# A change to a kernel

A Trainium2 kernel in raw Bass. Each change is traced through the code before it is run; then its result is given, and at the end why.

## The inputs

From the reference program:

~~~python
D_MODEL = 1024
BATCH = 1
SEQ = 256
DEPTH = 1
N_MIXERS = 4
NORM_EPS = 1e-6
NEG_INF = -1e30
F32 = jnp.float32
MOBA_HEADS = 16
MOBA_HEAD_DIM = D_MODEL // MOBA_HEADS
MOBA_BLOCK = 256
MOBA_TOPK = 3
MOBA_Q_CHUNK = 16
RWKV_HEAD_DIM = 64
RWKV_HEADS = D_MODEL // RWKV_HEAD_DIM
RWKV_DECAY_LORA = 64
RWKV_AAA_LORA = 64
RWKV_GATE_LORA = 160
RWKV_GN_EPS = 64e-5
RWKV_N_MIX = 6
SSD_D_INNER = 2 * D_MODEL
SSD_HEAD_DIM = 64
SSD_HEADS = SSD_D_INNER // SSD_HEAD_DIM
SSD_GROUPS = 4
SSD_STATE = 128
SSD_CONV = 4
SSD_CHUNK = 128
SSD_CONV_DIM = SSD_D_INNER + 2 * SSD_GROUPS * SSD_STATE
SSD_IN_DIM = SSD_D_INNER + SSD_CONV_DIM + SSD_HEADS
SSD_NORM_EPS = 1e-5
CONF_KERNEL = 31
CONF_LN_EPS = 1e-5
D_FF = 2816
FFN_CONV = 3
HEAD_DIM = 64
N_SB_HEADS = 8
N_FOX_HEADS = 8
SB_WIDTH = N_SB_HEADS * HEAD_DIM
FOX_WIDTH = N_FOX_HEADS * HEAD_DIM
MIX_WIDTH = SB_WIDTH + FOX_WIDTH
IN_WIDTH = 3 * SB_WIDTH + 3 * FOX_WIDTH + N_FOX_HEADS
BLOCK_Q = 128
N_MOD = 9
EPS = 1e-6
def setup_inputs(seed=0):
    out = dict(first_inputs(seed))
    for name, value in second_inputs(seed + 1).items():
        if name != "x":
            out[name + "_2"] = value
    return out
def setup_inputs(seed=0):
    import zlib
    import numpy as np
    out = dict(_drawn_inputs(seed))
    spreads = {}
    factors = {'norm_mix': 6.647,
     'norm_ffn': 3.605,
     'ffn_conv_b': 6.878,
     'b_mod_2': 3.667,
     'g_ffn1_2': 6.365,
     'g_mix_2': 4.587,
     'g_q_2': 8.0,
     'g_k_2': 8.0,
     'g_ffn2_2': 7.975}
    for name, (base, spread) in spreads.items():
        noise = np.random.default_rng([zlib.crc32(name.encode()), seed]).standard_normal(out[name].shape)
        drawn = base * np.exp(spread * noise) if base else spread * noise
        out[name] = jnp.asarray(drawn.astype(out[name].dtype))
    for name, factor in factors.items():
        out[name] = (out[name] * factor).astype(out[name].dtype)
    return out
~~~

## The kernel

This version passes the check below. Parts that the changes do not touch are left out, as marked.

~~~python
from contextlib import ExitStack
import numpy as np
import concourse.bass as bass
from concourse import mybir
ALU = mybir.AluOpType
ACT = mybir.ActivationFunctionType
F32 = mybir.dt.float32
F32R = mybir.dt.float32r
BF16 = mybir.dt.bfloat16
AX_X = mybir.AxisListType.X
P = 128
S = 256
D = 1024
KD = D // P
FF = 2816
KF = FF // P
C = 256
KS = 8
SA = S + 2
# ... lines 20 to 22 left out
VEC = ("norm_mix", "norm_ffn", "norm_final", "g_ffn1_2", "g_mix_2", "g_ffn2_2", "b_mod_2")
VC = {name: 8 * i for i, name in enumerate(VEC)}
LAST_AGE = 4
LAG = 1
RAW = 3
# ... lines 28 to 33 stand in the diff
FFN_OF = {"up1": 0, "down1": 0, "up2": 1, "down2": 1, "up4": 2, "down4": 2}
NEXT_NORM = {"o1": "up1", "down1": "up2", "down2": "qkv3", "o3": "up4"}
def slab_table(a):
    def slabs_of(tag, w, k_tiles, cols, width=C):
        found = []
        for c0 in cols:
# ... lines 40 to 53 left out
    up, down, w_in = a["ffn_w_up"][0], a["ffn_w_down"][0], a["w_in_2"][0]
    allc = range(0, D, C)
    phases = [
# ... lines 57 to 62 left out
        ("qkv3", slabs_of("f", w_in, KD, [2976], 104)
         + slabs_of("qkv", w_in, KD, [0, 512, 1024, 1536, 2048, 2560, 256, 768, 1280, 1792, 2304, 2816])),
        ("o3", o_slabs(a["w_o_2"][0])),
        ("up4", pairs(("g", "u"), (a["w2_gate_2"][0], a["w2_up_2"][0]), KD, range(0, FF, C))),
        ("down4", slabs_of("down", a["w2_down_2"][0], KF, allc)),
# ... lines 68 to 77 stand in the diff
class Steps:
    def __init__(self):
        self.list, self.place, self.count = [], {}, {}
    def put(self, kind, *key):
        n = self.count.get(kind, 0) + 1
        self.count[kind] = n
        self.place[(kind,) + key] = n
        self.list.append((kind,) + key)
    def nth(self, kind, *key):
        return self.place[(kind,) + key]
class Plan:
    def __init__(self, slabs):
        self.slabs = slabs
        self.st = st = Steps()
        self.chunk_done = {}
        self.groups = []
        self.heads = []
# ... lines 95 to 100 stand in the diff
        todo, offered, rounded = [], {}, []
        def offer(i, k_end=None):
            if i >= len(slabs):
# ... lines 104 to 140 left out
        def mod_step():
            u = mod["u"]
            c, kt = divmod(u, 8)
# ... lines 144 to 187 left out
        def attend():
# ... lines 189 to 199 left out
            for head in old:
                advance(*head)
# ... lines 202 to 207 stand in the diff
            ph, tag, c0 = self.groups[g]
            if tag == "qkv":
                st.put("evict", g, 0)
                base = qkv_base(ph, c0)
                if ph == "qkv3" and (4 <= base < 8 or 12 <= base < 16):
# ... lines 213 to 235 left out
            else:
                st.put("evict", g, 0)
                if ph == "down4":
                    for n in (c0 // P, c0 // P + 1):
# ... lines 240 to 245 stand in the diff
                    st.put("sq", to, c0 // C)
        done = 0
        for i, (ph, tag, c0, k0, nk, last, width, _) in enumerate(slabs):
            first = ph != prev
            prev = ph
# ... lines 251 to 257 stand in the diff
            if tag == "o" and first:
                o_group = group
            g = o_group + c0 // C if tag == "o" else group
# ... lines 261 to 266 stand in the diff
                while tag == "o" and kg not in o_ready:
                    if not flight and not waiting:
                        pend()
                    attend()
                if deferred and kt == 2:
                    st.put("norm", norm)
# ... lines 273 to 279 stand in the diff
                    done += 1
                    self.chunk_done[i, kt // 2] = done
                    offer(i + SPL, kt + 1)
# ... lines 283 to 301 left out
            if tag == "qkv":
                pending.append(("unlock", ph, c0))
            if i + 1 < len(slabs) and slabs[i + 1][0] != ph and ph in NEXT_NORM:
                norm = NEXT_NORM[ph]
# ... lines 306 to 314 stand in the diff
    def wait_ge(self, sem, value):
        if value > 0 and self.seen.get(sem.name, 0) < value:
            self.eng.wait_ge(sem, value)
            self.seen[sem.name] = value
def build_program(nc, a, out):
    with ExitStack() as ctx:
        def sb(name, shape, dt=F32):
            return ctx.enter_context(nc.sbuf_tensor(name, shape, dt))
        def sem(name):
            return ctx.enter_context(nc.semaphore(name))
        banks = [ctx.enter_context(nc.psum_tensor(f"bank{i}", [P, 512], F32)) for i in range(8)]
        raw = sb("raw", [P, RAW, KS, C])
# ... lines 327 to 341 stand in the diff
        identf = sb("identf", [P, P])
        meanf = sb("meanf", [P, P])
# ... lines 344 to 350 left out
        vec = cols[:, 0:P]
# ... lines 352 to 354 left out
        modT = sb("modT", [P, 72])
        msum = sb("msum", [P, 72])
        gcol = sb("gcol", [P, 8])
        hcol = sb("hcol", [P, 8])
        shb = sb("shb", [P, 8, 2])
        bcol = sb("bcol", [P, 4])
        epsc = sb("epsc", [P, 2])
# ... lines 362 to 367 stand in the diff
        Ohi = sb("Ohi", [P, KD, S], F32R)
        Olo = sb("Olo", [P, KD, S], F32R)
        Vn = sb("Vn", [P, 2, D])
        FA = sb("FA", [P, 4, S], F32R)
# ... lines 372 to 384 stand in the diff
        s_x = [sem(f"s_x{q}") for q in range(4)]
        s_first = [sem(f"s_first{q}") for q in range(4)]
        s_raw = [sem(f"s_raw{q}") for q in range(RAW)]
        s_mring = [sem(f"s_mring{q}") for q in range(MR)]
        s_out = [sem(f"s_out{q}") for q in range(4)]
        s_vec, s_rest, s_fmove = sem("s_vec"), sem("s_rest"), sem("s_fmove")
        s_const, s_eps, s_shb0 = sem("s_const"), sem("s_eps"), sem("s_shb0")
        s_whi, s_wlo, s_chunk = sem("s_whi"), sem("s_wlo"), sem("s_chunk")
# ... lines 393 to 398 stand in the diff
        s_gcol0, s_gcol, s_hcol = sem("s_gcol0"), sem("s_gcol"), sem("s_hcol")
        s_xeven, s_xscaled = sem("s_xeven"), sem("s_xscaled")
        s_cond, s_cact, s_msum, s_mod = sem("s_cond"), sem("s_cact"), sem("s_msum"), sem("s_mod")
        s_scaled = sem("s_scaled")
        s_conv0, s_conv1, s_silu, s_h0, s_h1 = (sem(n) for n in ("s_conv0", "s_conv1", "s_silu", "s_h0", "s_h1"))
        s_hhi, s_hlo = sem("s_hhi"), sem("s_hlo")
        s_scores, s_max, s_exp, s_inv, s_scale = (sem(n) for n in ("s_scores", "s_max", "s_exp", "s_inv", "s_scale"))
        s_stick, s_sp, s_lb = sem("s_stick"), sem("s_sp"), sem("s_lb")
        s_tpe, s_tfree, s_w, s_val, s_ohi, s_olo = (sem(n) for n in ("s_tpe", "s_tfree", "s_w", "s_val", "s_ohi", "s_olo"))
        s_lsum, s_vn = sem("s_lsum"), sem("s_vn")
        s_gq, s_qsq, s_qln, s_qr, s_qkn = (sem(n) for n in ("s_gq", "s_qsq", "s_qln", "s_qr", "s_qkn"))
        s_f1, s_f2, s_f3, s_f4, s_fsplit, s_fset = (sem(n) for n in ("s_f1", "s_f2", "s_f3", "s_f4", "s_fsplit", "s_fset"))
        t_use = {step: k for k, step in enumerate(s for s in st.list if s[0] in ("turn", "later", "vturn", "qkn"))}
        soft = {n: k + 1 for k, n in enumerate(m for m, h in enumerate(heads) if h[0] != "sb")}
        stick = {n: k + 1 for k, n in enumerate(m for m, h in enumerate(heads) if h[0] == "sb")}
        sq_parts = [(s[1], s[2], j) for s in st.list if s[0] == "sq" for j in range(2 if s[1] == "up2" else 1)]
        sq_index = {part: k + 1 for k, part in enumerate(sq_parts)}
        acc_index = {part: k + 1 for k, part in enumerate(p for p in sq_parts if p[1] > 0 and p != ("up1", 3, 0))}
# ... lines 417 to 423 stand in the diff
        NORMS = ("qkv1", "up1", "up2", "qkv3", "up4")
        SHIFTED = {"up2": 1, "qkv3": 2, "up4": 3}
        ROOT_OF = {"qkv1": 1, "up1": 2, "up2": 3, "qkv3": 5, "up4": 6}
        SHIFT_OF = {"up2": (0, 1, "g_ffn1_2"), "qkv3": (3, 4, "g_mix_2"), "up4": (6, 7, "g_ffn2_2")}
        GATE_OF = {"down2": (2, 0.5), "o3": (5, 1.0), "down4": (8, 0.5)}
# ... lines 429 to 431 left out
        def chunk_of_group(g):
            i = last_slab[g]
# ... lines 434 to 439 stand in the diff
            return h // 2, 64 * (h % 2)
        block = ctx.enter_context(nc.Block())
        @block.sync
        def _(sp):
            need = Once(sp)
            def load(i):
# ... lines 446 to 448 left out
                if i >= RAW:
                    q = (slabs[i - RAW][4] + 1) // 2 - 1
                    need.wait_ge(s_wlo, nth("lo", i - RAW, q))
# ... lines 452 to 457 left out
            def store(n):
                g = res_group("down4", n)
# ... lines 460 to 466 stand in the diff
                sp.dma_start(raw[:, 0, 2 * q:2 * q + 2, :], slabs[0][7][:, 2 * q:2 * q + 2, :]).then_inc(s_first[q], 16)
            load(1)
# ... lines 469 to 485 left out
            def put(t, value):
                need.wait_ge(s_const, made[0])
                pool.memset(t, value).then_inc(s_const, 1)
                made[0] += 1
# ... lines 490 to 526 left out
        def _(act):
# ... lines 528 to 535 left out
            def silu():
                if table[0] != "silu":
                    act.add_instruction(mybir.InstLoadActFuncSet(
                        name=nc.get_next_instruction_name(), engine=mybir.EngineType.Activation, act_func_set_id=18))
                    table[0] = "silu"
# ... lines 541 to 544 left out
            def weights(i, q):
# ... lines 546 to 550 left out
                need.wait_ge(s_chunk, plan.chunk_done.get((i - SPL, q), 0))
                act.activation(whi[:, i % SPL, k0:k1, 0:width], raw[:, i % RAW, k0:k1, 0:width], ACT.Copy).then_inc(s_whi, 1)
            def x_here(ph, n):
                if ph == "qkv1":
                    need.wait_ge(s_x[n // 2], 16)
                    return
                g = res_group(BEFORE[ph], n)
# ... lines 558 to 564 stand in the diff
                    need.wait_ge(s_vec, 16)
                    g = vec[:, VC["norm_mix"] + n:VC["norm_mix"] + n + 1]
# ... lines 567 to 573 stand in the diff
                x_here(ph, 2 * q)
                if not (ph == "up1" and q == 3):
                    x_here(ph, 2 * q + 1)
                for j in range(2 if ph == "up2" else 1):
# ... lines 578 to 580 left out
                    else:
                        need.wait_ge(s_acc, acc_index["up1", 2, 0] if ph == "up1" and q == 3 else acc_index[ph, q, j] - 1)
                        o = sq[:, :, :]
                    if ph == "up1" and q == 3:
                        act.activation(o[:, 0, :], XT[:, 6, :], ACT.Square)
                        x_here(ph, 7)
                        act.activation(o[:, 1, :], XT[:, 7, :], ACT.Square).then_inc(s_sq, 1)
# ... lines 588 to 600 left out
            def root(o, src, e):
                need.wait_ge(s_root, ln[0])
                act.activation(lnb[:, :], src, ACT.Ln, bias=epsc[:, e:e + 1]).then_inc(s_ln, 1)
                ln[0] += 1
                need.wait_ge(s_ln, ln[0])
                act.activation(o, lnb[:, :], ACT.Exp, scale=-0.5).then_inc(s_root, 1)
            def norm(ph):
# ... lines 608 to 611 left out
                if ph == "up2":
                    root(Rr[:, 0, :], b[:, S:2 * S], 1)
                    root(Rr[:, 1, :], b[:, 0:S], 0)
                else:
# ... lines 616 to 627 stand in the diff
                act.activation(cact[:, :], cact[:, :], ACT.Silu).then_inc(s_cact, 1)
            def evict(g, part):
                ph, tag, c0 = groups[g]
                bk, j = pair_of(g), c0 // C
                if tag == "f":
# ... lines 633 to 638 left out
                    act.activation(y, y, ACT.Exp, scale=-1.0).then_inc(s_f2, 1)
                    need.wait_ge(s_f2, 2)
                    act.activation(y, y, ACT.Ln, bias=1.0).then_inc(s_f2, 1)
                    need.wait_ge(s_f3, 2)
                    act.activation(fr[p, 0, :], F, ACT.Copy).then_inc(s_f4, 1)
# ... lines 644 to 650 stand in the diff
                elif tag in ("cg", "cu"):
                    half, sl = (0, 0) if tag == "cg" else (22, 2)
                    if part == 0:
                        need.wait_ge(s_chunk, chunk_of_group(g))
                        need.wait_ge(s_rest, 16)
                        need.wait_ge(s_h1, conv_g[g] // 2)
                        for i in range(2):
                            c = half + 2 * j + i
# ... lines 659 to 672 stand in the diff
                elif tag == "u" and part == 1:
                    hidden_hi(g)
            def hidden_hi(g):
                ph, tag, c0 = groups[g]
                n = 2 * (c0 // C)
                need.wait_ge(s_h0, pair_g[g])
                act.activation(Hhi[:, n, :], hb[:, 0, :], ACT.Copy).then_inc(s_hhi, 1)
# ... lines 680 to 686 stand in the diff
                i = n % 4
                exp_ln()
                if heads[n][0] == "sb":
# ... lines 690 to 692 left out
                    if n >= 4:
                        need.wait_ge(s_tpe, t_use["turn" if heads[n - 4][0] != "sb" else "later", n - 4] + 1)
                        need.wait_ge(s_w, plan.w_of[n - 4])
                    act.activation(lb, b[:, 0:3 * P], ACT.Abs).then_inc(s_stick, 1)
                    need.wait_ge(s_stick, 3 * k - 2)
                    act.activation(lb, lb, ACT.Exp, scale=-1.0).then_inc(s_stick, 1)
# ... lines 699 to 746 left out
        def _(dve):
# ... lines 748 to 750 left out
            dve.memset(shb[:, :, :], 0.0).then_inc(s_shb0, 1)
            def weights(i, q):
                width, k0, k1 = slabs[i][6], 2 * q, 2 * q + 2
                hi, lo = whi[:, i % SPL, k0:k1, 0:width], wlo[:, i % SPL, k0:k1, 0:width]
                need.wait_ge(s_whi, nth("hi", i, q))
                dve.tensor_tensor(lo, raw[:, i % RAW, k0:k1, 0:width], hi.bitcast(F32), ALU.subtract).then_inc(s_wlo, 1)
# ... lines 757 to 763 stand in the diff
                need.wait_ge(s_vec, 16)
                dve.tensor_tensor(fcol[:, :], vec[:, f0:f0 + 8], vec[:, f0:f0 + 8], ALU.mult).then_inc(s_fcol0, 1)
            def add_squares(ph, q):
                if q == 0 or (ph == "up1" and q == 3):
                    return
                for j in range(2 if ph == "up2" else 1):
                    need.wait_ge(s_sq, sq_index[ph, q, j])
                    need.wait_ge(s_acc, acc_index[ph, q, j] - 1)
# ... lines 772 to 790 stand in the diff
                k = SHIFTED[ph]
                need.wait_ge(s_mod, max(c_shift, c_scale) + 1)
                ins = dve.scalar_tensor_tensor(out=gcol[:, :], in0=modT[:, scv:scv + 8], scalar=1.0, in1=vec[:, g0:g0 + 8],
                                               op0=ALU.add, op1=ALU.mult)
                if ph == "up2":
                    ins.then_inc(s_gcol0, 1)
                    need.wait_ge(s_gcol0, 1)
                    f0 = VC["norm_final"]
                    ins = dve.tensor_tensor(gcol[:, :], gcol[:, :], vec[:, f0:f0 + 8], ALU.mult)
                ins.then_inc(s_gcol, 1)
# ... lines 801 to 807 stand in the diff
                dve.tensor_scalar(hcol[:, :], modT[:, 8 * cs:8 * cs + 8], 1.0, scl, ALU.add, ALU.mult).then_inc(s_hcol, 1)
            def first_columns():
                scale_q()
                norm_columns()
            def scale_q():
                need.wait_ge(s_rest, 16)
                dve.tensor_scalar(gqk[:, 0:4], gqk[:, 0:4], 0.125, None, ALU.mult).then_inc(s_gq, 1)
# ... lines 815 to 820 left out
            def mod_out(c):
                bm = VC["b_mod_2"] + 8 * c
                need.wait_ge(s_msum, 8 * c + 8)
                dve.tensor_tensor(modT[:, 8 * c:8 * c + 8], msum[:, 8 * c:8 * c + 8], vec[:, bm:bm + 8], ALU.add).then_inc(s_mod, 1)
            def scale_x(n):
# ... lines 826 to 831 stand in the diff
                                         op0=ALU.mult, op1=ALU.mult).then_inc(s_xscaled, 1)
# ... lines 833 to 839 stand in the diff
                    scl = 0.125 if c0 < D else 1.0
# ... lines 841 to 846 stand in the diff
                    base = qkv_base(ph, c0)
                    scl = 0.125 if c0 < 512 else 1.0
                    for i in range(2):
                        dve.tensor_tensor(QKV[:, base + i, :], banks[bk[i]][:, 0:S], Rr[:, 0, :], ALU.mult).then_inc(s_scaled, 1)
                    for i in range(2):
                        o = QKV[:, base + i, :]
                        need.wait_ge(s_scaled, 2 * mul_g[g] - 1 + i)
                        ins = dve.tensor_scalar(o, o, banks[bk[i]][:, S:S + 1], scl, ALU.add, ALU.mult)
                    ins.then_inc(s_evicted, 1)
                elif tag == "f":
                    evict_f(g, bk[0])
                elif tag in ("cg", "cu"):
                    half, sl = (0, 0) if tag == "cg" else (22, 2)
                    if part in (1, 2):
                        for i in range(2):
# ... lines 862 to 867 left out
                            ins = dve.scalar_tensor_tensor(
                                out=y[:, part:S], in0=banks[bk[i]][:, 0:S - part], scalar=cvec[:, 2 - part, c:c + 1],
                                in1=y[:, part:S], op0=ALU.mult, op1=ALU.add)
                            if part == 1:
                                ins.then_inc(s_conv1, 1)
# ... lines 873 to 879 stand in the diff
                            ins = dve.tensor_tensor(hb[:, i, :], ca[:, 2 + i, :], ca[:, i, :], ALU.mult)
                            if i == 0:
                                ins.then_inc(s_h0, 1)
                            else:
# ... lines 884 to 889 stand in the diff
                        dve.tensor_tensor(ca[:, i, :], banks[bk[i]][:, 0:S], Rr[:, 0, :], ALU.mult).then_inc(s_scaled, 1)
                    need.wait_ge(s_silu, 2 * silu_g[g] - 2)
# ... lines 892 to 897 stand in the diff
                        for i in range(2):
                            dve.tensor_tensor(ca[:, 2 + i, :], banks[bk[i]][:, 0:S], Rr[:, 0, :], ALU.mult).then_inc(s_scaled, 1)
                    elif part == 1:
                        need.wait_ge(s_hlo, 2 * pair_g[g] - 2)
                        for i in range(2):
                            need.wait_ge(s_scaled, 2 * mul_g[g] - 1 + i)
                            need.wait_ge(s_silu, 2 * silu_g[g - 1] - 1 + i)
                            ins = dve.scalar_tensor_tensor(out=hb[:, i, :], in0=ca[:, 2 + i, :], scalar=banks[bk[i]][:, S:S + 1],
                                                           in1=ca[:, i, :], op0=ALU.add, op1=ALU.mult)
                            if i == 0:
                                ins.then_inc(s_h0, 1)
                            else:
                                ins.then_inc(s_evicted, 1)
                    else:
                        hidden_lo(g)
                else:
# ... lines 914 to 916 left out
                    for i in range(2):
                        n = c0 // P + i
                        x, b = XT[:, n, :], banks[bk[i]]
                        if ph == "o1":
                            need.wait_ge(s_x[n // 2], 16)
                            need.wait_ge(s_alo, n + 1)
                            need.wait_ge(s_acc, acc_index["qkv1", 3, 0])
                        elif ph == "down1":
                            need.wait_ge(s_latey, n + 1)
# ... lines 926 to 934 stand in the diff
                            ins = dve.tensor_tensor(x, b[:, 0:S], x, ALU.add)
                        else:
                            ins = dve.scalar_tensor_tensor(out=x, in0=b[:, 0:S], scalar=hcol[:, n:n + 1], in1=x,
                                                           op0=ALU.mult, op1=ALU.add)
                        if i == 0:
                            ins.then_inc(s_xeven, 1)
                        else:
                            ins.then_inc(s_evicted, 1)
            def hidden_lo(g):
                n = 2 * (groups[g][2] // C)
                for i in range(2):
                    need.wait_ge(s_hhi, 2 * pair_g[g] - 1 + i)
                    dve.tensor_tensor(Hlo[:, n + i, :], hb[:, i, :], Hhi[:, n + i, :].bitcast(F32), ALU.subtract).then_inc(s_hlo, 1)
            def evict_f(g, b):
# ... lines 949 to 951 left out
                dve.tensor_tensor(x, banks[b][p, 0:S], Rr[p, 0, :], ALU.mult).then_inc(s_f1, 1)
                need.wait_ge(s_f1, 1)
                dve.tensor_scalar(x, x, banks[b][p, S:S + 1], None, ALU.add).then_inc(s_f1, 1)
                need.wait_ge(s_f1, 2)
                need.wait_ge(s_rest, 16)
                dve.tensor_scalar(x, x, bfc[p, 0:1], None, ALU.add).then_inc(s_f1, 1)
                need.wait_ge(s_f2, 3)
                dve.scalar_tensor_tensor(out=x, in0=x, scalar=0.0, in1=y, op0=ALU.min, op1=ALU.subtract).then_inc(s_f3, 1)
                need.wait_ge(s_f3, 1)
# ... lines 961 to 967 stand in the diff
                if heads[n][0] == "sb":
                    return
                b = banks[S_BANKS[n % 2]]
# ... lines 971 to 976 left out
            def scale(n):
# ... lines 978 to 1003 left out
            def qk_norm(base):
                need.wait_ge(s_qr, nth("qkn", base))
                need.wait_ge(s_gq, 1)
                for n in (base, base + 1):
                    q = QKV[:, n, :]
                    gi = n - 4 if n < 8 else n - 8
                    ins = dve.scalar_tensor_tensor(out=q, in0=q, scalar=gqk[:, gi:gi + 1], in1=tmp[:, 2 + n % 2, :],
                                                   op0=ALU.mult, op1=ALU.mult)
                ins.then_inc(s_qkn, 1)
            part_of = {"lo": weights, "ain": a_in, "sq": add_squares, "latey": late_y, "latelo": late_lo, "modul": modulate,
                       "hcol": gates, "gq": first_columns, "mod": mod_dot, "modout": mod_out, "xscale": scale_x, "evict": evict,
                       "scores": peak, "scale": scale, "stsum": stick_sum, "later": later, "values": values, "qkn": qk_norm}
            for step in st.list:
                if step[0] in part_of:
                    part_of[step[0]](*step[1:])
# ... lines 1019 to 1044 stand in the diff
                    m = 104 if tag == "f" else P
                    hi = whi[:, i % SPL, kt, j * P:j * P + m]
                    lo = wlo[:, i % SPL, kt, j * P:j * P + m]
                    o = banks[pair_of(g)[j]][0:m, 0:ncol]
                    pe.matmul(o, hi, xh, start=kg == 0, stop=False)
                    pe.matmul(o, hi, xl, start=False, stop=False)
                    ins = pe.matmul(o, lo, xh, start=False, stop=last and kt == nk - 1)
                if kt % 2 == 1:
                    ins.then_inc(s_chunk, 1)
            def norm(ph):
# ... lines 1055 to 1057 left out
                for j in range(2 if ph == "up2" else 1):
                    need.wait_ge(s_acc, acc_index[ph, 2 if late else 3, j])
                    for t in range(2):
                        ins = pe.matmul(b[:, j * S:(j + 1) * S], meanf[:, :], acc[:, j, t, :], start=t == 0, stop=t == 1 and not late)
                if late:
                    need.wait_ge(s_sq, sq_index[ph, 3, 0])
                    for t in range(2):
                        ins = pe.matmul(b[:, 0:S], meanf[:, :], sq[:, t, :], start=False, stop=t == 1)
                ins.then_inc(s_sums, 1)
            def scores(n):
                kind, ph, h = heads[n]
# ... lines 1069 to 1075 stand in the diff
                elif n >= 2:
                    need.wait_ge(s_lb, stick[n - 2])
                if kind == "sb":
                    for o0, k0, q0, cut in ((0, 0, 0, True), (P, 0, P, False), (S, P, P, True)):
                        ins = pe.matmul(b[:, o0:o0 + P], k[:, k0:k0 + P], q[:, q0:q0 + P], start=True, stop=not cut)
                        if cut:
                            ins = pe.matmul(b[:, o0:o0 + P], identb[:, :], negs[:, :], start=False, stop=True)
                    ins.then_inc(s_scores, 1)
# ... lines 1084 to 1087 left out
                for o0, q0, nk in ((0, 0, P), (P, P, S)):
# ... lines 1089 to 1092 left out
                    ins = pe.matmul(b[:, o0:o0 + nk], identb[:, :], negb[:, 2 * P - nk:2 * P], start=False, stop=True)
                ins.then_inc(s_scores, 1)
            def turn(n):
# ... lines 1096 to 1098 left out
                for j in range(3):
                    ins = pe.transpose(b[:, j * P:(j + 1) * P], p[:, j * P:(j + 1) * P], identf[:, :])
# ... lines 1101 to 1121 left out
            def values(n):
# ... lines 1123 to 1126 left out
                need.wait_ge(s_w, plan.w_of[n])
                need.wait_ge(s_vn, nth("vturn", ph, 16 + f // 2 * 2))
                if h % 2 == 0:
                    need.wait_ge(s_olo, (nth("values", n) - 1) // 2)
                pe.matmul(o[:, 0:P], v0, w[:, 0:P], start=True, stop=True)
                pe.matmul(o[:, P:S], v0, w[:, P:S], start=True, stop=False)
# ... lines 1133 to 1139 stand in the diff
                    for h in range(2):
                        c = h * S + i * P
                        ins = pe.transpose(b[:, c:c + P], QKV[:, tile + i, h * P:(h + 1) * P], identf[:, :])
                ins.then_inc(s_tpe, 1)
            def qk_norm(base):
                need.wait_ge(s_qsq, nth("qkn", base))
# ... lines 1146 to 1183 left out
~~~

## The check

Each version is built for the chip and then run in the instruction-level simulator with its race detector on. The run must end, and the outputs must be finite and agree with the reference within bounds. A version can fail by a data race, a semaphore race, a deadlock, NaN or inf, wrong values, a read of memory that it has not written, or a refusal by the build. The simulator fills memory that was never written with NaN and refuses most reads of bytes that still belong to an earlier tile.

## Change 1, to the kernel above

~~~diff
--- before.py
+++ after.py
@@ -28,6 +28,10 @@
 SPL = 3
 MR = 3
 NMU = 72
+PAD_H = 104
+RAW_GROUPS = {"up2": 4, "qkv3": 3, "up4": 4}
+RAW_OF = {"up2": 0, "qkv3": 1, "up4": 2}
+LATE_OF = {"up1": 0, "up2": 1, "qkv3": 2, "up4": 3}
 S_BANKS = (4, 5)
 NORM_BANK, T_BANK, O_BANK = 4, 6, 7
 NORM_OF = {"qkv1": 0, "up1": 1, "up2": 2, "qkv3": 3, "up4": 4}
@@ -68,10 +72,9 @@
     ]
     return [(ph,) + s for ph, ss in phases for s in ss]
 MOD_STEPS = {
-    "qkv1": lambda i: int(i > 2) + int(i in (4, 7, 10)), "o1": lambda i: 1 + int(i == 12) - int(i == 17), "up1": lambda i: int(i == 30),
-    "down1": lambda i: 2 * int(i < 47), "up2": lambda i: int(i > 56) * (i % 2 + int(i % 8 == 0)),
-    "down2": lambda i: 2 * int(i < 85),
-    "qkv3": lambda i: 0, "o3": lambda i: 0, "up4": lambda i: int(i % 2 == 0), "down4": lambda i: 0}
+    "qkv1": lambda i: int(i > 2) + int(i in (4, 7, 10)), "o1": lambda i: int(i < 17), "up1": lambda i: int(i in (30, 34)),
+    "down1": lambda i: int(i < 51), "up2": lambda i: int(i >= 56) * (1 + int(i % 4 == 0)), "down2": lambda i: int(i < 84),
+    "qkv3": lambda i: int(i in (90, 92, 94, 96)), "o3": lambda i: 0, "up4": lambda i: int(i > 108) * int(i % 2 == 0), "down4": lambda i: 0}
 QKV3_TILE = {0: 0, 512: 8, 1024: 16, 1536: 4, 2048: 12, 2560: 20}
 def qkv_base(ph, c0):
     return c0 // P if ph == "qkv1" else QKV3_TILE[c0 // 512 * 512] + (c0 % 512) // P
@@ -95,6 +98,7 @@
         self.group_of = {}
         self.first_of = {}
         self.w_of = {}
+        self.unnormed = set()
         self.lay()
     def lay(self):
         slabs, st = self.slabs, self.st
@@ -202,6 +206,7 @@
             if waiting:
                 enter()
         group, o_group, prev = 0, 0, None
+        begun, ready = 0, []
         norm = "qkv1"
         deferred = []
         def evict(g):
@@ -240,6 +245,8 @@
                         st.put("out", n)
                 else:
                     to = NEXT_NORM[ph]
+                    if ph == "o3" and c0 == 0:
+                        st.put("modul", to)
                     if to != "up1":
                         for n in (c0 // P, c0 // P + 1):
                             st.put("ain", to, n)
@@ -251,7 +258,7 @@
             if ph == "qkv3" and first:
                 o_ready.clear()
                 v_ready.clear()
-            if first and tag in ("o", "down") and ph not in ("o1", "down4"):
+            if first and ph in ("down1", "down2"):
                 st.put("modul", NEXT_NORM[ph])
             if first and ph in ("down2", "down4", "o3"):
                 st.put("hcol", ph)
@@ -261,6 +268,9 @@
             self.group_of[i] = g
             if first:
                 self.first_of[ph] = i
+                begun = g
+            if ph in RAW_GROUPS and g - begun < RAW_GROUPS[ph]:
+                self.unnormed.add(g)
             fill_through(i)
             for kt in range(nk):
                 kg = k0 + kt
@@ -273,7 +283,16 @@
                     if norm == "up2":
                         scaling.extend(range(KD))
                     evict(deferred.pop())
+                    if ph in RAW_GROUPS:
+                        ready.extend(range(KD))
                 st.put("mm", i, kt)
+                if ready and not deferred and (kt % 2 == 0 or ph == "qkv3") and (i > self.first_of[ph] + 1 or kt > 3):
+                    n = ready.pop(0)
+                    st.put("latey", ph, n)
+                    if n:
+                        st.put("latelo", ph, n - 1)
+                    if n == KD - 1:
+                        st.put("latelo", ph, n)
                 if scaling and kt % 4 == 3 and i > 56:
                     st.put("xscale", scaling.pop(0))
                 if kt % 2 == 1:
@@ -306,9 +325,9 @@
                 if norm == "up1":
                     st.put("norm", norm)
                     for n in range(KD):
-                        st.put("latey", n)
+                        st.put("latey", norm, n)
                         for m in ([n - 1] if n else []) + ([n] if n == KD - 1 else []):
-                            st.put("latelo", m)
+                            st.put("latelo", norm, m)
 class Once:
     def __init__(self, eng):
         self.eng, self.seen = eng, {}
@@ -327,15 +346,18 @@
         whi = sb("whi", [P, SPL, KS, C], F32R)
         wlo = sb("wlo", [P, SPL, KS, C], F32R)
         XT = sb("XT", [P, KD, S])
-        Ahi_flat = sb("Ahi", [P, KD * SA], F32R)
-        Alo_flat = sb("Alo", [P, KD * SA], F32R)
+        sb("pad_a", [P, 48])
+        A = sb("A", [P, KD, 2, S], F32R)
+        Ahi, Alo = A[:, :, 0, :], A[:, :, 1, :]
         with ExitStack() as scope:
             ca = scope.enter_context(nc.sbuf_tensor("ca", [P, 4, S], F32))
             hb = scope.enter_context(nc.sbuf_tensor("hb", [P, 2, S], F32))
+            B = scope.enter_context(nc.sbuf_tensor("B", [P, KD, 2, SA], F32R))
+        Bhi, Blo = B[:, :, 0, :], B[:, :, 1, :]
         QKV = sb("QKV", [P, 24, S])
         mring = sb("mring", [P, MR, 1024])
         cact = sb("cact", [P, D])
-        Rr = sb("Rr", [P, 3, S])
+        Rr = sb("Rr", [P, 2, S])
         acc = sb("acc", [P, 2, 2, S])
         sq = sb("sq", [P, 2, S])
         tmp = sb("tmp", [P, 4, S])
@@ -362,6 +384,8 @@
         lnb = sb("lnb", [P, S])
         fcol = sb("fcol", [P, 8])
         rs = sb("rs", [P, 4, 4])
+        yb = sb("yb", [P, 4, S])
+        sb("pad_h", [P, PAD_H])
         with ExitStack() as scope:
             Hhi = scope.enter_context(nc.sbuf_tensor("Hhi", [P, KF, S], F32R))
             Hlo = scope.enter_context(nc.sbuf_tensor("Hlo", [P, KF, S], F32R))
@@ -372,13 +396,6 @@
         FB = sb("FB", [P, 4, S], F32R)
         fr = sb("fr", [P, 4, S], F32R)
         W8 = sb("W8", [P, 8, 3 * P])
-        def tiles_of(flat, ph):
-            row = SA if ph in SHIFTED else S
-            return flat[:, 0:KD * row].rearrange("p (k c) -> p k c", c=row)
-        def Ahi(ph):
-            return tiles_of(Ahi_flat, ph)
-        def Alo(ph):
-            return tiles_of(Alo_flat, ph)
         slabs = slab_table(a)
         plan = Plan(slabs)
         st, nth, heads, groups = plan.st, plan.st.nth, plan.heads, plan.groups
@@ -393,6 +410,7 @@
         s_evicted = sem("s_evicted")
         s_ahi, s_alo, s_ashift = sem("s_ahi"), sem("s_alo"), sem("s_ashift")
         s_shcopy, s_shhi = sem("s_shcopy"), sem("s_shhi")
+        s_nhi, s_nlo = sem("s_nhi"), sem("s_nlo")
         s_sq, s_acc, s_sums, s_ln, s_root = sem("s_sq"), sem("s_acc"), sem("s_sums"), sem("s_ln"), sem("s_root")
         s_fcol, s_fcol0 = sem("s_fcol"), sem("s_fcol0")
         s_latey = sem("s_latey")
@@ -417,7 +435,10 @@
         conv_g = {g: k for k, g in enumerate(g for g, x in enumerate(groups) if x[1] in ("cg", "cu"))}
         silu_g = {g: k + 1 for k, g in enumerate(g for g, x in enumerate(groups) if x[1] in ("cg", "g"))}
         pair_g = {g: k + 1 for k, g in enumerate(g for g, x in enumerate(groups) if x[1] in ("cu", "u"))}
-        mul_g = {g: k + 1 for k, g in enumerate(g for g, x in enumerate(groups) if x[1] in ("g", "u") or x[:2] == ("qkv3", "qkv"))}
+        unnormed = plan.unnormed
+        mul_g = {g: k + 1 for k, g in enumerate(g for g, x in enumerate(groups) if g in unnormed and x[1] != "f")}
+        by_silu = {g for g, x in enumerate(groups) if x[1] == "g" and g not in unnormed}
+        nth_evicted = {g: k + 1 for k, g in enumerate(g for g in range(len(groups)) if g not in by_silu)}
         res_g = {g: k + 1 for k, g in enumerate(g for g, x in enumerate(groups) if x[1] in ("o", "down"))}
         last_slab = {g: i for i, g in plan.group_of.items()}
         qkv_group = {(ph, qkv_base(ph, c0) + j): g for g, (ph, tag, c0) in enumerate(groups) if tag == "qkv" for j in range(2)}
@@ -434,6 +455,11 @@
             return plan.chunk_done[i, slabs[i][4] // 2 - 1]
         def res_group(ph, n):
             return next(g for g, x in enumerate(groups) if x[0] == ph and x[1] in ("o", "down") and x[2] // P in (n, n - 1))
+        def emptied(need, g):
+            if g in by_silu:
+                need.wait_ge(s_silu, 2 * silu_g[g])
+            elif g >= 0:
+                need.wait_ge(s_evicted, nth_evicted[g])
         BEFORE = {"up1": "o1", "up2": "down1", "qkv3": "down2", "up4": "o3"}
         def heads_tiles(n):
             kind, ph, h = heads[n]
@@ -460,7 +486,7 @@
                 if n % 2 == 0:
                     need.wait_ge(s_xeven, res_g[g])
                 else:
-                    need.wait_ge(s_evicted, g + 1)
+                    emptied(need, g)
                 sp.dma_start(out[:, n, :], XT[:, n, :]).then_inc(s_out[n // 2], 16)
             for q in range(4):
                 sp.dma_start(XT[:, 2 * q:2 * q + 2, :], a["xT"][:, 2 * q:2 * q + 2, :]).then_inc(s_x[q], 16)
@@ -558,7 +584,7 @@
                 if n % 2 == 0:
                     need.wait_ge(s_xeven, res_g[g])
                 else:
-                    need.wait_ge(s_evicted, g + 1)
+                    emptied(need, g)
             def a_in(ph, n):
                 x_here(ph, n)
                 if ph == "qkv1":
@@ -567,7 +593,8 @@
                 else:
                     need.wait_ge(s_gcol, SHIFTED[ph])
                     g = gcol[:, n:n + 1]
-                act.activation(Ahi(ph)[:, n, 0:S], XT[:, n, :], ACT.Copy, scale=g).then_inc(s_ahi, 1)
+                o = Bhi if ph in RAW_OF else Ahi
+                act.activation(o[:, n, 0:S], XT[:, n, :], ACT.Copy, scale=g).then_inc(s_ahi, 1)
             def squares(ph, q):
                 if q == 0:
                     exp_ln()
@@ -616,12 +643,16 @@
                     root(Rr[:, 0, :], b[:, 0:S], 0)
                 if ph in ("up1", "up2", "up4"):
                     silu()
-            def late_hi(n):
-                need.wait_ge(s_latey, n + 1)
-                act.activation(Ahi("up1")[:, n, 0:S], tmp[:, n % 4, :], ACT.Copy).then_inc(s_ahi, 1)
+            def late_hi(ph, n):
+                need.wait_ge(s_latey, 8 * LATE_OF[ph] + n + 1)
+                if ph == "up1":
+                    act.activation(Ahi[:, n, :], yb[:, n % 4, :], ACT.Copy).then_inc(s_ahi, 1)
+                else:
+                    sh = 8 * SHIFT_OF[ph][0] + n
+                    act.activation(Ahi[:, n, :], yb[:, n % 4, :], ACT.Identity, bias=modT[:, sh:sh + 1]).then_inc(s_nhi, 1)
             def shift_hi(ph):
                 need.wait_ge(s_shcopy, SHIFTED[ph])
-                act.activation(Ahi(ph)[:, :, S:SA], shb[:, :, :], ACT.Copy).then_inc(s_shhi, 1)
+                act.activation(Bhi[:, :, S:SA], shb[:, :, :], ACT.Copy).then_inc(s_shhi, 1)
             def condition():
                 need.wait_ge(s_cond, 16)
                 silu()
@@ -644,7 +675,7 @@
                 elif tag == "qkv":
                     base = qkv_base(ph, c0)
                     if ph == "qkv3" and (4 <= base < 8 or 12 <= base < 16):
-                        need.wait_ge(s_evicted, g + 1)
+                        emptied(need, g)
                         if nth("qkn", base) > 1:
                             need.wait_ge(s_qkn, nth("qkn", base) - 1)
                         act.activation(tmp[:, 0:2, :], QKV[:, base:base + 2, :], ACT.Square).then_inc(s_qsq, 1)
@@ -659,14 +690,20 @@
                             act.activation(ca[:, sl + i, :], banks[bk[i]][:, 0:S], ACT.Identity, bias=cvec[:, 3, c:c + 1],
                                            scale=cvec[:, 2, c:c + 1]).then_inc(s_conv0, 1)
                     elif part == 3 and tag == "cg":
-                        need.wait_ge(s_evicted, g + 1)
+                        emptied(need, g)
                         silu()
                         for i in range(2):
                             act.activation(ca[:, i, :], ca[:, i, :], ACT.Silu).then_inc(s_silu, 1)
                     elif part == 3:
                         hidden_hi(g)
+                elif tag == "g" and g not in unnormed:
+                    need.wait_ge(s_chunk, chunk_of_group(g))
+                    emptied(need, g - 1)
+                    silu()
+                    for i in range(2):
+                        act.activation(ca[:, i, :], banks[bk[i]][:, 0:S], ACT.Silu).then_inc(s_silu, 1)
                 elif tag == "g":
-                    need.wait_ge(s_evicted, g + 1)
+                    emptied(need, g)
                     silu()
                     for i in range(2):
                         act.activation(ca[:, i, :], ca[:, i, :], ACT.Silu, bias=bcol[:, i:i + 1]).then_inc(s_silu, 1)
@@ -680,7 +717,7 @@
                 if tag == "cu":
                     need.wait_ge(s_h1, pair_g[g])
                 else:
-                    need.wait_ge(s_evicted, g + 1)
+                    emptied(need, g)
                 act.activation(Hhi[:, n + 1, :], hb[:, 1, :], ACT.Copy).then_inc(s_hhi, 1)
             def first_pass(n):
                 b = banks[S_BANKS[n % 2]]
@@ -757,7 +794,8 @@
             def a_in(ph, n):
                 g = vec[:, VC["norm_mix"] + n:VC["norm_mix"] + n + 1] if ph == "qkv1" else gcol[:, n:n + 1]
                 need.wait_ge(s_ahi, 8 * NORM_OF[ph] + n + 1)
-                dve.scalar_tensor_tensor(out=Alo(ph)[:, n, 0:S], in0=XT[:, n, :], scalar=g, in1=Ahi(ph)[:, n, 0:S].bitcast(F32),
+                hi, lo = (Bhi, Blo) if ph in RAW_OF else (Ahi, Alo)
+                dve.scalar_tensor_tensor(out=lo[:, n, 0:S], in0=XT[:, n, :], scalar=g, in1=hi[:, n, 0:S].bitcast(F32),
                                          op0=ALU.mult, op1=ALU.subtract).then_inc(s_alo, 1)
             def norm_columns():
                 f0 = VC["norm_final"]
@@ -772,19 +810,32 @@
                     dve.tensor_tensor(acc[:, j, :, :], acc[:, j, :, :], sq[:, :, :], ALU.add).then_inc(s_acc, 1)
             def have_r(ph):
                 need.wait_ge(s_root, ROOT_OF[ph])
-            def late_y(n):
-                have_r("up1")
-                g = res_group("o1", n)
-                need.wait_ge(s_evicted, g + 1)
-                if n >= 4:
-                    need.wait_ge(s_ahi, 8 + n - 3)
-                    need.wait_ge(s_alo, 8 + n - 3)
-                f0 = VC["norm_ffn"] + n
-                dve.scalar_tensor_tensor(out=tmp[:, n % 4, :], in0=XT[:, n, :], scalar=vec[:, f0:f0 + 1], in1=Rr[:, 0, :],
+            def late_y(ph, n):
+                have_r(ph)
+                k = 8 * LATE_OF[ph] + n
+                if ph == "up1":
+                    emptied(need, res_group("o1", n))
+                    if n >= 4:
+                        need.wait_ge(s_ahi, 8 + n - 3)
+                        need.wait_ge(s_alo, 8 + n - 3)
+                    gain = vec[:, VC["norm_ffn"] + n:VC["norm_ffn"] + n + 1]
+                else:
+                    if n >= 4:
+                        need.wait_ge(s_nhi, 8 * RAW_OF[ph] + n - 3)
+                        need.wait_ge(s_nlo, 8 * RAW_OF[ph] + n - 3)
+                    gain = gcol[:, n:n + 1]
+                dve.scalar_tensor_tensor(out=yb[:, n % 4, :], in0=XT[:, n, :], scalar=gain, in1=Rr[:, 0, :],
                                          op0=ALU.mult, op1=ALU.mult).then_inc(s_latey, 1)
-            def late_lo(n):
-                need.wait_ge(s_ahi, 8 + n + 1)
-                dve.tensor_tensor(Alo("up1")[:, n, 0:S], tmp[:, n % 4, :], Ahi("up1")[:, n, 0:S].bitcast(F32), ALU.subtract).then_inc(s_alo, 1)
+            def late_lo(ph, n):
+                y, hi, lo = yb[:, n % 4, :], Ahi[:, n, :].bitcast(F32), Alo[:, n, :]
+                if ph == "up1":
+                    need.wait_ge(s_ahi, 8 + n + 1)
+                    dve.tensor_tensor(lo, y, hi, ALU.subtract).then_inc(s_alo, 1)
+                else:
+                    sh = 8 * SHIFT_OF[ph][0] + n
+                    need.wait_ge(s_nhi, 8 * RAW_OF[ph] + n + 1)
+                    dve.scalar_tensor_tensor(out=lo, in0=y, scalar=modT[:, sh:sh + 1], in1=hi,
+                                             op0=ALU.add, op1=ALU.subtract).then_inc(s_nlo, 1)
             def modulate(ph):
                 c_shift, c_scale, gname = SHIFT_OF[ph]
                 scv, g0, sh = 8 * c_scale, VC[gname], 8 * c_shift
@@ -801,7 +852,7 @@
                 need.wait_ge(s_shb0, 1)
                 dve.tensor_copy(shb[:, :, 0], modT[:, sh:sh + 8]).then_inc(s_shcopy, 1)
                 need.wait_ge(s_shhi, k)
-                dve.tensor_tensor(Alo(ph)[:, :, S:SA], shb[:, :, :], Ahi(ph)[:, :, S:SA].bitcast(F32), ALU.subtract).then_inc(s_ashift, 1)
+                dve.tensor_tensor(Blo[:, :, S:SA], shb[:, :, :], Bhi[:, :, S:SA].bitcast(F32), ALU.subtract).then_inc(s_ashift, 1)
             def gates(ph):
                 cs, scl = GATE_OF[ph]
                 need.wait_ge(s_mod, cs + 1)
@@ -826,6 +877,7 @@
                 g = res_group("down1", n)
                 need.wait_ge(s_root, ROOT_OF["up2"] + 1)
                 need.wait_ge(s_alo, 16 + n + 1)
+                need.wait_ge(s_latey, 8 * LATE_OF["up2"] + n + 1)
                 need.wait_ge(s_acc, acc_index["up2", 3, 1])
                 f0 = VC["norm_final"] + n
                 dve.scalar_tensor_tensor(out=XT[:, n, :], in0=XT[:, n, :], scalar=vec[:, f0:f0 + 1], in1=Rr[:, 1, :],
@@ -833,7 +885,7 @@
             def evict(g, part):
                 ph, tag, c0 = groups[g]
                 bk, j = pair_of(g), c0 // C
-                if part == 0:
+                if part == 0 and g not in by_silu:
                     need.wait_ge(s_chunk, chunk_of_group(g))
                 if tag == "qkv" and ph == "qkv1":
                     have_r(ph)
@@ -841,6 +893,12 @@
                     for i in range(2):
                         ins = dve.scalar_tensor_tensor(out=QKV[:, c0 // P + i, :], in0=banks[bk[i]][:, 0:S], scalar=scl,
                                                        in1=Rr[:, 0, :], op0=ALU.mult, op1=ALU.mult)
+                    ins.then_inc(s_evicted, 1)
+                elif tag == "qkv" and g not in unnormed:
+                    base = qkv_base(ph, c0)
+                    scl = 0.125 if c0 < 512 else 1.0
+                    for i in range(2):
+                        ins = dve.tensor_scalar(QKV[:, base + i, :], banks[bk[i]][:, 0:S], scl, None, ALU.mult)
                     ins.then_inc(s_evicted, 1)
                 elif tag == "qkv":
                     have_r(ph)
@@ -873,7 +931,7 @@
                         if part == 2:
                             ins.then_inc(s_evicted, 1)
                     elif part == 3 and tag == "cu":
-                        need.wait_ge(s_evicted, g + 1)
+                        emptied(need, g)
                         need.wait_ge(s_hlo, 2 * pair_g[g] - 2)
                         for i in range(2):
                             need.wait_ge(s_silu, 2 * silu_g[g - 1] - 1 + i)
@@ -884,6 +942,8 @@
                                 ins.then_inc(s_h1, 1)
                     elif part == 4:
                         hidden_lo(g)
+                elif g in by_silu:
+                    pass
                 elif tag == "g":
                     have_r(ph)
                     for i in range(2):
@@ -892,6 +952,18 @@
                     for i in range(2):
                         ins = dve.tensor_copy(bcol[:, i:i + 1], banks[bk[i]][:, S:S + 1])
                     ins.then_inc(s_evicted, 1)
+                elif tag == "u" and g not in unnormed:
+                    if part == 0:
+                        need.wait_ge(s_hlo, 2 * pair_g[g] - 2)
+                        for i in range(2):
+                            need.wait_ge(s_silu, 2 * silu_g[g - 1] - 1 + i)
+                            ins = dve.tensor_tensor(hb[:, i, :], banks[bk[i]][:, 0:S], ca[:, i, :], ALU.mult)
+                            if i == 0:
+                                ins.then_inc(s_h0, 1)
+                            else:
+                                ins.then_inc(s_evicted, 1)
+                    elif part == 4:
+                        hidden_lo(g)
                 elif tag == "u":
                     if part == 0:
                         have_r(ph)
@@ -926,9 +998,11 @@
                         elif ph == "down2":
                             need.wait_ge(s_xscaled, n + 1)
                         elif ph == "o3":
+                            need.wait_ge(s_latey, 8 * LATE_OF["qkv3"] + n + 1)
                             need.wait_ge(s_alo, 24 + n + 1)
                             need.wait_ge(s_acc, acc_index["qkv3", 3, 0])
                         else:
+                            need.wait_ge(s_latey, 8 * LATE_OF["up4"] + n + 1)
                             need.wait_ge(s_alo, 32 + n + 1)
                             need.wait_ge(s_acc, acc_index["up4", 3, 0])
                         if not gate:
@@ -961,7 +1035,7 @@
                 dve.tensor_tensor_scan(F, x, x, 0.0, ALU.add, ALU.bypass).then_inc(s_f3, 1)
                 need.wait_ge(s_f4, 1)
                 dve.tensor_tensor(fr[p, 1, :], F, fr[p, 0, :].bitcast(F32), ALU.subtract).then_inc(s_evicted, 1)
-                need.wait_ge(s_evicted, g + 1)
+                emptied(need, g)
                 for q in range(2):
                     dve.tensor_scalar(fr[p, 2 + q, :], fr[p, q, :].bitcast(F32), -1.0, None, ALU.mult).then_inc(s_fsplit, 1)
             def peak(n):
@@ -1019,26 +1093,30 @@
         @block.tensor
         def _(pe):
             need = Once(pe)
-            def here(tag, ph, kg):
+            def here(tag, ph, kg, g):
                 if tag == "o":
                     need.wait_ge(s_olo, (0 if ph == "o1" else 8) + kg + 1)
                     return Ohi[:, kg, :], Olo[:, kg, :], S
                 if tag == "down":
                     need.wait_ge(s_hlo, KF * FFN_OF[ph] + kg + 1)
                     return Hhi[:, kg, :], Hlo[:, kg, :], S
-                need.wait_ge(s_alo, 8 * NORM_OF[ph] + kg + 1)
-                if ph in SHIFTED:
+                if g in unnormed:
+                    need.wait_ge(s_alo, 8 * NORM_OF[ph] + kg + 1)
                     need.wait_ge(s_ashift, SHIFTED[ph])
-                    return Ahi(ph)[:, kg, :], Alo(ph)[:, kg, :], SA
-                return Ahi(ph)[:, kg, :], Alo(ph)[:, kg, :], S
+                    return Bhi[:, kg, :], Blo[:, kg, :], SA
+                if ph in RAW_OF:
+                    need.wait_ge(s_nlo, 8 * RAW_OF[ph] + kg + 1)
+                else:
+                    need.wait_ge(s_alo, 8 * NORM_OF[ph] + kg + 1)
+                return Ahi[:, kg, :], Alo[:, kg, :], S
             def multiply(i, kt):
                 ph, tag, c0, k0, nk, last, width, _ = slabs[i]
                 g = plan.group_of[i]
                 kg = k0 + kt
                 need.wait_ge(s_wlo, nth("lo", i, kt // 2))
-                xh, xl, ncol = here(tag, ph, kg)
+                xh, xl, ncol = here(tag, ph, kg, g)
                 if kg == 0:
-                    need.wait_ge(s_evicted, g - 1)
+                    emptied(need, g - 2)
                 if tag == "down" and i == plan.first_of[ph] and kt == 0:
                     pe.matmul(banks[NORM_BANK][:, 511:512], meanf[:, :], meanf[:, 0:1], start=True, stop=True)
                 for j in range(1 if tag == "f" else 2):
@@ -1069,7 +1147,7 @@
                 f, po = h // 2, 64 * (h % 2)
                 b = banks[S_BANKS[n % 2]]
                 q, k = QKV[po:po + 64, f, :], QKV[po:po + 64, 8 + f, :]
-                need.wait_ge(s_evicted, max(qkv_group[ph, f], qkv_group[ph, 8 + f]) + 1)
+                emptied(need, max(qkv_group[ph, f], qkv_group[ph, 8 + f]))
                 need.wait_ge(s_const, n_const)
                 if n >= 2 and n - 2 in soft:
                     need.wait_ge(s_exp, soft[n - 2])
@@ -1133,7 +1211,7 @@
                 pe.matmul(o[:, P:S], v1, w[:, S:S + P], start=False, stop=True).then_inc(s_val, 1)
             def v_turn(ph, tile):
                 b = banks[T_BANK]
-                need.wait_ge(s_evicted, qkv_group[ph, tile] + 1)
+                emptied(need, qkv_group[ph, tile])
                 need.wait_ge(s_const, n_const)
                 t_free("vturn", ph, tile)
                 for i in range(2):
~~~

### Trace

1. Hunks in order.
- Constants: `RAW_GROUPS`, `RAW_OF`, `LATE_OF`, `PAD_H`; `MOD_STEPS` redistributed.
- Plan: `unnormed`, `begun`, `ready`; "modul" for up4 moves behind the evict of o3 column 0; "latey"/"latelo" gain a phase and are also placed in up2, qkv3 and up4.
- SBUF: `A` [P,8,2,256] replaces the two flat buffers; `B` [P,8,2,258] joins the `ca`/`hb` scope; `Rr` drops to 2 rows; `yb` and two pads are added.
- Counters: `by_silu`, `nth_evicted`, `emptied`, `s_nhi`, `s_nlo`; `mul_g` counts only unnormed groups.
- ACT: raw input goes to `Bhi`; `late_hi` adds the shift; direct `Silu` from PSUM.
- DVE: `late_y`/`late_lo` by phase; short evictions for normed qkv and u; extra `s_latey` waits.
- PE: `here` chooses B or A; `emptied(need, g - 2)`.

2. Space. `B` takes 8·2·258·4 = 16512 bytes behind ca (4096) and hb (2048), ending at 22656. The scope closes and `QKV` (24576) starts at the same place, so `mring` is not reached. Elsewhere: A −128, pad_a +192, Rr −1024, yb +4096, pad_h +416, net +3552. Several buffers (`cols` among them) are in lines left out, so the total cannot be formed. Printed root targets are `Rr[:, 0, :]` and `Rr[:, 1, :]`, which two rows hold.

3. Does B, over QKV tiles 6 to 22, get destroyed in qkv3 while still read? Groups are f, c0=0, c0=512, then 1024. With `RAW_GROUPS["qkv3"]` 3, the first three read B. Group 1 evicts to tiles 0 and 1 (ca bytes). Group 2 evicts to tiles 8 and 9 (bytes 8192 to 10240, inside B), but only after `need.wait_ge(s_chunk, chunk_of_group(g))`, and it is the last reader of B. The Trainium skill's TensorE page has matmuls complete in program order, so the earlier groups have read as well. Later QKV writes come after.

4. Does filling B for up4 hit live QKV? `a_in` runs after an o3 group is evicted. That group needs all eight kg, hence all 16 heads' scores and V transposes. The shift columns would have come too early at the first o3 slab; the hunk puts "modul" after `st.put("evict", g, 0)` for c0 == 0. DVE has then waited on that group's chunk, and ACT's `shift_hi` waits `s_shcopy` behind it. Ordered. For up2, QKV from qkv1 is dead by down1; for qkv3, the first four up2 groups were evicted long before the down2 "modul".

5. Who writes A before its first read? In up2 (first slab 52, deducing 6 slabs per o phase), suppose the deferred evict pops in slab 53 before kt 4. Then slab 53 at kt 4, 6 places n=0,1; slab 54 n=2..5; slab 55 n=6 at kt 0 and n=7, with its latelo, at kt 2. Group 4 starts at slab 56. In qkv3 (86 first) every kt counts: slab 87 kt 4..7 gives n=0..3, slab 88 kt 0..3 gives n=4..7, and group 3 starts at 89. PE waits `s_nlo` at 8·RAW_OF+kg+1. The pop's own condition is partly left out, but the limits leave room.

6. yb ring of 4. `late_y(n=4)` waits `s_nhi` and `s_nlo` ≥ 8r+1, exactly n=0's readers; n=7 waits 8r+4, n=3's. At the next phase n=0..3 reuse slots last read by n=4..7; `have_r` follows root, sums and acc, which DVE incremented after those reads. The old bytes of A are protected by the same chain, since PE issues the norm sums after the previous phase's matmuls. ACT's read of `modT` follows `s_latey`, behind `modulate`'s `s_mod` wait on DVE.

7. Does xscale overwrite XT before `late_y` of up2 reads it? It begins at slab 57 kt 3, n=0, when all eight lates are placed, by slab 55 kt 2. The added wait at 8·1+n+1 refers to an earlier DVE step. o3 and down4 likewise wait 16+n+1 and 24+n+1.

8. Do modulation chunks arrive in time? The old table offers 12+4+1+14+11+22+11 = 75 steps, above NMU = 72. New running totals: qkv1 12, o1 15, up1 17, down1 28, up2 51, down2 61, qkv3 65. Needs: up2 columns 16 by slab 40 (17); qkv3 columns 40 by 74 (51); o3 gate 48 by 99 (65); up4 columns 64 by the o3 eviction (65). The up4 entry offers 9 more, 74 in all; chunk 8 finishes at slab 122, before down4. Whether steps stop at 72 is in lines left out.

9. Silu groups. For normed g, ACT waits its chunk and `emptied(need, g - 1)`, so ca's previous reader (u of g−1) is done. For g=4, g−1=3 is unnormed and increments `s_evicted`. PE reuses the bank after `s_silu` = 2·silu_g. DVE's u waits 2·silu_g−1+i before reading ca, and `s_hlo` 2·pair−2 before writing hb. Each `s_evicted` threshold skips exactly the `by_silu` groups, and evictions run in group order. `emptied` at −2 or −1 does nothing, as intended. Operands are legal: one PSUM tensor per DVE instruction, fp32 reads.

10. Is `hidden_lo` reached for normed u? The new branch tests `part == 4`, where the unnormed branch used `else`. The parts that the plan gives u lie in lines left out. If they were 0, 1, 2, `s_hlo` would stall and the kernel would deadlock; 0, 1, 4 fits both branches and cu's own numbering. Nothing printed decides it.

11. Arithmetic. Normed A is x·gain·r + shift, hi by ACT `Identity` with bias, lo by DVE against that hi. A normed qkv group with `c0 < 512` needs only 0.125, the others 1.0; the unnormed formula r·raw + shift column agrees. `s_scaled` gets two increments per unnormed g, u or qkv, and f is excluded from `mul_g`.

12. Weighing. No printed line shows a fault. The riskiest new access is group 2's write of QKV tiles 8 and 9 over B, closed by its `s_chunk` wait; the up4 shift columns are closed by the moved "modul". What remains open is the space total, the u part numbers and the step cap. A pass is the forecast.

Verdict before the run: it passes the check (chance of passing: 70 in 100).

### Result

The version passed the check.

## Why change 1 passed

A near version failed with a data race:

~~~text
RaceCondition: Single-core race (core 0)
WRITE(B) without proper synchronization with prior op READ(QKV) which is PE instruction #4914, but this WRITE is only synchronized with PE instructions through #4898.
Prior Instruction I-10723 :  PE Matmult wait:S[s_exp]>=21 out=[dt.float32@bank4_set:[[512, 128], [1, 128]]] in=[dt.float32@QKV_set+3840:[[6144, 64], [1, 128]], dt.float32@QKV_set+1792:[[6144, 64], [1, 128]]] start_tensor_calc=True stop_tensor_calc=False tile_size=(64, 128) tile_position=(0, 0) 
[cut]
~~~

From that version to this one:

~~~diff
--- before.py
+++ after.py
@@ -29,5 +29,5 @@
 MR = 3
 NMU = 72
-PAD_H = 56
+PAD_H = 104
 RAW_GROUPS = {"up2": 4, "qkv3": 3, "up4": 4}
 RAW_OF = {"up2": 0, "qkv3": 1, "up4": 2}
@@ -246,4 +246,6 @@
                 else:
                     to = NEXT_NORM[ph]
+                    if ph == "o3" and c0 == 0:
+                        st.put("modul", to)
                     if to != "up1":
                         for n in (c0 // P, c0 // P + 1):
@@ -257,5 +259,5 @@
                 o_ready.clear()
                 v_ready.clear()
-            if first and tag in ("o", "down") and ph not in ("o1", "down4"):
+            if first and ph in ("down1", "down2"):
                 st.put("modul", NEXT_NORM[ph])
             if first and ph in ("down2", "down4", "o3"):
~~~

`B` shares its bytes with `QKV`: `ca` and `hb` take 6144 bytes, so `B` starts at tile 6. For up4 its shift columns must not be written while qkv3 tiles still feed attention. The passing code puts "modul" for up4 inside the o3 eviction, after `st.put("evict", g, 0)` for `c0 == 0`. DVE there waits `s_chunk` for a group that multiplies all eight kg of O, so every head's score matmuls and V transposes, which read `QKV`, are done; `shift_hi` on ACT follows `s_shcopy`.

The near version put "modul" at the first o3 slab, where `attend()` still runs heads. Its message names a PE matmul reading QKV at elements 3840 and 1792, tiles 15 and 7, so f = 7. The writer is not named. The `Bhi` shift columns for k = 0 and k = 4 lie at bytes 7168 and 15424, inside tiles 7 and 15; no `Blo` shift column falls in either. The `a_in` writes of `Bhi` and `Blo` for up4 also reach these tiles, but in both versions they wait for an o3 eviction. That leaves ACT's `shift_hi` among the printed writes of `B`. The other differing line, `PAD_H`, sizes a pad that is declared after both buffers.

The deciding rule, no write of aliased bytes before the last read is waited for, rests on the message and the code; the Trainium skill's TensorE page supplies matmul completion in program order. The chip was not run.

The trace in hindsight. Step 4 decided it: it named the moved "modul" and the `s_chunk` wait behind it, which is what the near version lacked. Recounted: `B` ends at 22656 bytes, the net growth is 3552, and the modulation totals 12, 15, 17, 28, 51, 61, 65 and 74 hold. Step 5 rests on a supposed pop of the deferred eviction and on deduced slab numbers. Steps 2, 8 and 10 left the space total, the cap at 72 and the u part numbers to left-out lines; the pass settles those three for the simulator.

To carry over. When a new buffer is laid over another that is dead only in some phases, find the earliest instruction that writes any part of it, small side columns included, and check that its engine has waited on the last reader of the old contents.
